# Gathered-row cumulative sum per batch, followed by a matrix product

A Trainium2 kernel in Tile, and a series of changes to it. Each change is traced through the code, then its result is given.

The kernel splits the 16 batches of 2048 indices into 256 tiles of 128 rows, handled as 128 groups of two. Pool gathers the rows into `g32`, ACT casts them to fp16 in `g16`, and TensorE multiplies them by the triangular mask `ut` into a `pa` bank, which gives the running sums inside a tile in transposed form. VectorE adds the last column of the previous tile and writes `cst`; TensorE multiplies that by `w16` into `pb`, ACT copies it to `ob`, and SP stores it. The indices are first turned to one per partition by a TensorE transpose against `ident`. Everything runs in one critical section in which hand-counted semaphores (`s_g`, `s_c`, `s_a`, `s_d`, `s_b`, `s_e`, `s_o`) order both the data and the reuse of each buffer ring.

## The reference

~~~python
import numpy as np
def setup_inputs():
    B, S, N, D = (16, 4096, 2048, 512)
    return {'x': np.random.randn(B, S, D).astype(np.float32), 'indices': np.sort(np.stack([np.random.choice(S, N, replace=False) for _ in range(B)]), axis=1).astype(np.int64), 'w': np.random.randn(D, D).astype(np.float32)}
def reference(x, indices, w):
    B, S, D = x.shape
    N = indices.shape[1]
    b_idx = np.arange(B)[:, None]
    gathered = x[b_idx, indices, :].copy()
    cs = np.cumsum(gathered, axis=1)
    return np.matmul(cs, w).astype(np.float32)
import numpy as _np_drawn
_drawn = setup_inputs
def setup_inputs():
    _np_drawn.random.seed(137565180)
    return _drawn()
~~~

## The kernel

This version passes the check below.

~~~python
from contextlib import ExitStack
import concourse.bass as bass
import concourse.tile as tile
from concourse import bass_utils, mybir
from concourse._compat import with_exitstack
P = 128
FP32 = mybir.dt.float32
FP16 = mybir.dt.float16
U32 = mybir.dt.uint32
class Lane:
    def __init__(self, eng):
        self.eng = eng
        self.seen = {}
    def need(self, sem, value):
        if value > 0 and self.seen.get(sem.num, 0) < value:
            self.eng.wait_ge(sem, value)
            self.seen[sem.num] = value
@with_exitstack
def kernel_body(
    ctx: ExitStack,
    tc: tile.TileContext,
    x: bass.AP,
    indices: bass.AP,
    w: bass.AP,
    out: bass.AP,
):
    nc = tc.nc
    B, S, D = x.shape
    N = indices.shape[1]
    R = 2
    Q = P // R
    DC = D // P
    NT = N // P
    T = B * NT
    G = T // R
    GB = NT // R
    KI = T // P
    FIRST = R
    NG = 16
    NH = 3
    NA = 4
    NB = 2
    NC = 4
    NO = 8
    AH = 2
    assert D == 512 and N % (R * P) == 0 and T % P == 0
    x_flat = x.rearrange("b s d -> (b s) d")
    const = ctx.enter_context(tc.tile_pool(name="const", bufs=1))
    ps = ctx.enter_context(tc.tile_pool(name="ps", bufs=1, space=bass.MemoryType.PSUM))
    idx_first = const.tile([P, FIRST, 2], U32)
    idx64 = const.tile([P, KI, 2 * P], U32)
    idxf = const.tile([P, KI, P], FP32)
    idxg = const.tile([P, KI, P], U32)
    w32 = const.tile([P, DC, D], FP32)
    w16 = const.tile([P, DC, D], FP16)
    ut = const.tile([P, R, Q], FP16)
    ident = const.tile([P, P], FP32)
    g32 = [const.tile([P, R, D], FP32, name=f"g32_{i}") for i in range(NG // R)]
    g16 = [const.tile([P, R, D], FP16, name=f"g16_{i}") for i in range(NH)]
    cst = [const.tile([P, DC, R, P], FP16, name=f"cst{i}") for i in range(NC)]
    ob = [const.tile([P, R, D], FP32, name=f"ob{i}") for i in range(NO)]
    pa = [ps.tile([P, DC, R, Q], FP32, name=f"pa{i}") for i in range(NA)]
    pb = [ps.tile([P, R, D], FP32, name=f"pb{i}") for i in range(NB)]
    ctx.enter_context(tc.tile_critical(no_gpsimd_drain=False))
    def sem(name):
        return tc.alloc_semaphore(name)
    s_first, s_w, s_ut, s_wc, s_if, s_pt, s_prep = (
        sem(f"s_{n}") for n in ("first", "w", "ut", "wc", "if", "pt", "prep")
    )
    s_idx = [sem(f"s_idx{k}") for k in range(KI)]
    s_g = [sem(f"s_g{i}") for i in range(NG)]
    s_o = [sem(f"s_o{i}") for i in range(NO)]
    s_c = sem("s_c")
    s_a = sem("s_a")
    s_d = sem("s_d")
    s_b = sem("s_b")
    s_e = sem("s_e")
    pool, pe, dve, act, sp = (
        Lane(e) for e in (nc.gpsimd, nc.tensor, nc.vector, nc.scalar, nc.sync)
    )
    def gather(t):
        g, r = divmod(t, R)
        pool.need(s_c, g + 1 - NG // R)
        if t < FIRST:
            pool.need(s_first, 16)
            ap = idx_first[:, t, 0:1]
        else:
            pool.need(s_prep, t // P + 1)
            ap = idxg[:, t // P, t % P : t % P + 1]
        nc.gpsimd.indirect_dma_start(
            out=g32[g % (NG // R)][:, r, :],
            out_offset=None,
            in_=x_flat,
            in_offset=bass.IndirectOffsetOnAxis(ap=ap, axis=0),
            element_offset=(t // NT) * S * D,
        ).then_inc(s_g[t % NG], 16)
    def cast(g):
        for t in range(R * g, R * g + R):
            act.need(s_g[t % NG], 16 * (t // NG + 1))
        act.need(s_a, R * (g - NH + 1))
        nc.scalar.copy(out=g16[g % NH][:], in_=g32[g % (NG // R)][:]).then_inc(s_c, 1)
    def sums(t):
        g, r = divmod(t, R)
        pe.need(s_c, g + 1)
        pe.need(s_ut, 4)
        pe.need(s_d, t - NA + 1)
        for c in range(DC):
            mm = nc.tensor.matmul(
                out=pa[t % NA][:, c],
                lhsT=g16[g % NH][:, r, c * P : (c + 1) * P],
                rhs=ut[:],
                start=(c == 0),
                stop=(c == DC - 1),
            )
        mm.then_inc(s_a, 1)
    def carry(t):
        g, r = divmod(t, R)
        dve.need(s_b, R * (g - NC + 1))
        dve.need(s_a, t + 1)
        dst = cst[g % NC][:, :, :, r * Q : (r + 1) * Q]
        if t % NT == 0:
            nc.vector.tensor_copy(out=dst, in_=pa[t % NA][:]).then_inc(s_d, 1)
            return
        e = (r - 1) % R
        last = cst[(t - 1) // R % NC][:, :, R - 1, e * Q + Q - 1 : e * Q + Q]
        dve.need(s_d, t)
        nc.vector.tensor_tensor(
            out=dst,
            in0=pa[t % NA][:],
            in1=last.unsqueeze(2).broadcast_to([P, DC, R, Q]),
            op=mybir.AluOpType.add,
        ).then_inc(s_d, 1)
    def project(g, j):
        pe.need(s_wc, 1)
        pe.need(s_d, R * (g + 1))
        pe.need(s_e, g - NB + 1)
        for c in range(DC):
            mm = nc.tensor.matmul(
                out=pb[g % NB][:, j],
                lhsT=cst[g % NC][:, c, j, :],
                rhs=w16[:, c, :],
                start=(c == 0),
                stop=(c == DC - 1),
            )
        mm.then_inc(s_b, 1)
    def drain(g):
        act.need(s_o[g % NO], 16 * (g // NO))
        act.need(s_b, R * (g + 1))
        nc.scalar.copy(out=ob[g % NO][:], in_=pb[g % NB][:]).then_inc(s_e, 1)
    def store(g):
        b, h = divmod(g, GB)
        dst = out[b, h * R * P : (h + 1) * R * P, :].rearrange("(p j) d -> p j d", j=R)
        sp.need(s_e, g + 1)
        nc.sync.dma_start(out=dst, in_=ob[g % NO][:]).then_inc(s_o[g % NO], 16)
    with nc.allow_non_contiguous_dma(reason="a few indices, one per partition"):
        nc.sync.dma_start(
            out=idx_first[:],
            in_=indices[0, 0 : FIRST * P].bitcast(U32).rearrange("(t p w) -> p t w", p=P, w=2),
        ).then_inc(s_first, 16)
    idx_rows = indices.bitcast(U32).rearrange("b (t q) -> (b t) q", q=2 * P)
    for k in range(KI):
        nc.sync.dma_start(
            out=idx64[:, k, :], in_=idx_rows[k * P : (k + 1) * P, :]
        ).then_inc(s_idx[k], 16)
    nc.sync.dma_start(out=w32[:], in_=w.rearrange("(c p) d -> p c d", p=P)).then_inc(s_w, 16)
    for g in range(G):
        store(g)
    for g in range(G - NO, G):
        sp.need(s_o[g % NO], 16 * (g // NO + 1))
    nc.gpsimd.memset(ident[:], 1.0).then_inc(s_ut, 1)
    nc.gpsimd.memset(ut[:], 1.0).then_inc(s_ut, 1)
    pool.need(s_ut, 2)
    nc.gpsimd.affine_select(
        out=ident[:],
        in_=ident[:],
        compare_op=mybir.AluOpType.is_equal,
        fill=0.0,
        base=0,
        pattern=[[-1, P]],
        channel_multiplier=1,
    ).then_inc(s_ut, 1)
    nc.gpsimd.affine_select(
        out=ut[:],
        in_=ut[:],
        compare_op=mybir.AluOpType.is_ge,
        fill=0.0,
        base=0,
        pattern=[[1, R], [R, Q]],
        channel_multiplier=-1,
    ).then_inc(s_ut, 1)
    for t in range(T):
        gather(t)
    for k in range(KI):
        dve.need(s_idx[k], 16)
        nc.vector.tensor_copy(out=idxf[:, k, :], in_=idx64[:, k, 0::2]).then_inc(s_if, 1)
    for k in range(KI):
        pe.need(s_ut, 3)
        pe.need(s_if, k + 1)
        nc.tensor.transpose(
            out=pb[k % NB][:, 0, :P], in_=idxf[:, k, :], identity=ident[:]
        ).then_inc(s_pt, 1)
    for k in range(KI):
        dve.need(s_pt, k + 1)
        nc.vector.tensor_copy(out=idxg[:, k, :], in_=pb[k % NB][:, 0, :P]).then_inc(s_prep, 1)
    for t in range(T):
        carry(t)
    for t in range(R * AH):
        sums(t)
    pe.need(s_prep, KI)
    for g in range(G):
        for j in range(R):
            t = R * (g + AH) + j
            if t < T:
                sums(t)
            project(g, j)
    cast(0)
    act.need(s_w, 16)
    nc.scalar.copy(out=w16[:], in_=w32[:]).then_inc(s_wc, 1)
    for g in range(1, AH + 1):
        cast(g)
    for g in range(G):
        if g + AH + 1 < G:
            cast(g + AH + 1)
        drain(g)
_INS = ['x', 'indices', 'w']
_OUTS = [((16, 2048, 512), 'float32')]
def kernel(**inputs):
    import numpy as _np
    import concourse.bacc as _bacc
    import concourse.tile as _tile
    from concourse import mybir as _mybir
    from concourse.bass_utils import run_bass_kernel_spmd as _run
    nc = _bacc.Bacc("TRN2", target_bir_lowering=False, num_devices=1)
    arrays, args = {}, []
    for name in _INS:
        a = _np.ascontiguousarray(inputs[name])
        if a.dtype.kind in "iu":
            a = a.astype(_np.int64)
        arrays[f"in_{name}_dram"] = a
        args.append(nc.dram_tensor(f"in_{name}_dram", a.shape, _mybir.dt.from_np(a.dtype), kind="ExternalInput").ap())
    for i, (shape, dtype) in enumerate(_OUTS):
        dt = _mybir.dt.from_np(_np.dtype(dtype))
        args.append(nc.dram_tensor(f"out_{i}_dram", shape, dt, kind="ExternalOutput").ap())
    with _tile.TileContext(nc) as tc:
        kernel_body(tc, *args)
    r = _run(nc, [arrays], core_ids=[0])
    got = tuple(r.results[0][f"out_{i}_dram"] for i in range(len(_OUTS)))
    return got[0]
~~~

## The check

Each version is built for the chip and then run in the instruction-level simulator with its race detector on. The run must end, and the outputs must be finite and agree with the reference within bounds. A version can fail by a data race (a PSUM bank conflict among them), a semaphore race, a deadlock, NaN or inf, wrong values, a read of memory that it has not written, or a refusal by the build. The simulator fills memory that was never written with NaN and refuses most reads of bytes that still belong to an earlier tile. Tile gives a tile its slot at its first write; tiles of one tag take their slots in the order in which the code first writes them, while other ready work may be reordered; a deadlock over slots is found when the kernel is built.

## Change 1, to the kernel above

~~~diff
--- before.py
+++ after.py
@@ -61,7 +61,7 @@
     ob = [const.tile([P, R, D], FP32, name=f"ob{i}") for i in range(NO)]
     pa = [ps.tile([P, DC, R, Q], FP32, name=f"pa{i}") for i in range(NA)]
     pb = [ps.tile([P, R, D], FP32, name=f"pb{i}") for i in range(NB)]
-    ctx.enter_context(tc.tile_critical(no_gpsimd_drain=False))
+    ctx.enter_context(tc.tile_critical(no_gpsimd_drain=True))
     def sem(name):
         return tc.alloc_semaphore(name)
     s_first, s_w, s_ut, s_wc, s_if, s_pt, s_prep = (
~~~

The change sets `no_gpsimd_drain` to True in the `tile_critical` call, so the section no longer ends with its own GpSimd drain. Two things are to be checked: whether every gather issued on the Pool queue has completed, through waits on `s_g`, before the section ends, and whether the last waits of SP on `s_o` cover all work still in flight at that point.

Each of the 256 calls of `gather(t)` adds 16 to `s_g[t % NG]`, so each of the 16 semaphores ends at 256. `cast(g)` runs on ACT for all 128 groups and waits with `act.need(s_g[t % NG], 16 * (t // NG + 1))` for both of its gathers; for t = 255 that asks 256 of `s_g[15]`. Gather t waits for `s_c` at g - 7, so gather t - 16 has been cast and no two gathers in flight share a semaphore. The two memsets and two `affine_select` calls are counted on `s_ut`, and `sums` waits for 4. Every Pool result is therefore collected by another engine.

`store(127)` waits for `s_e` at 128, which needs `drain(127)`, which needs `s_b` at 256, hence every projection, carry, sum and cast. The last eight waits of SP ask each `s_o` for `16 * (g // NO + 1)`, that is 256, the sum of its 16 stores. All 128 stores have landed by then, and nothing remains for a closing GpSimd drain to collect.

Verdict: it passes the check.

Result: the version passed the check.

## Change 2, on top of change 1

~~~diff
--- before.py
+++ after.py
@@ -37,11 +37,12 @@
     KI = T // P
     FIRST = R
     NG = 16
-    NH = 3
+    NH = 4
     NA = 4
     NB = 2
     NC = 4
     NO = 8
+    LOOP = 4
     AH = 2
     assert D == 512 and N % (R * P) == 0 and T % P == 0
     x_flat = x.rearrange("b s d -> (b s) d")
@@ -99,11 +100,14 @@
             act.need(s_g[t % NG], 16 * (t // NG + 1))
         act.need(s_a, R * (g - NH + 1))
         nc.scalar.copy(out=g16[g % NH][:], in_=g32[g % (NG // R)][:]).then_inc(s_c, 1)
-    def sums(t):
+    def sums(t, first=0):
         g, r = divmod(t, R)
-        pe.need(s_c, g + 1)
-        pe.need(s_ut, 4)
-        pe.need(s_d, t - NA + 1)
+        if isinstance(first, int):
+            pe.need(s_c, g + 1)
+            pe.need(s_ut, 4)
+            pe.need(s_d, t - NA + 1)
+        elif r == 0:
+            nc.tensor.wait_ge(s_c, first + (g + 1))
         for c in range(DC):
             mm = nc.tensor.matmul(
                 out=pa[t % NA][:, c],
@@ -130,10 +134,14 @@
             in1=last.unsqueeze(2).broadcast_to([P, DC, R, Q]),
             op=mybir.AluOpType.add,
         ).then_inc(s_d, 1)
-    def project(g, j):
-        pe.need(s_wc, 1)
-        pe.need(s_d, R * (g + 1))
-        pe.need(s_e, g - NB + 1)
+    def project(g, j, first=0):
+        if isinstance(first, int):
+            pe.need(s_wc, 1)
+            pe.need(s_d, R * (g + 1))
+            pe.need(s_e, g - NB + 1)
+        elif j == 0:
+            nc.tensor.wait_ge(s_d, R * first + R * (g + 1))
+            nc.tensor.wait_ge(s_e, first + (g - NB + 1))
         for c in range(DC):
             mm = nc.tensor.matmul(
                 out=pb[g % NB][:, j],
@@ -190,6 +198,7 @@
     ).then_inc(s_ut, 1)
     for t in range(T):
         gather(t)
+    nc.gpsimd.drain()
     for k in range(KI):
         dve.need(s_idx[k], 16)
         nc.vector.tensor_copy(out=idxf[:, k, :], in_=idx64[:, k, 0::2]).then_inc(s_if, 1)
@@ -204,15 +213,21 @@
         nc.vector.tensor_copy(out=idxg[:, k, :], in_=pb[k % NB][:, 0, :P]).then_inc(s_prep, 1)
     for t in range(T):
         carry(t)
+    def step(g, first=0):
+        for j in range(R):
+            project(g, j, first)
+            if not isinstance(first, int) or g + AH < G:
+                sums(R * (g + AH) + j, first)
     for t in range(R * AH):
         sums(t)
     pe.need(s_prep, KI)
-    for g in range(G):
-        for j in range(R):
-            t = R * (g + AH) + j
-            if t < T:
-                sums(t)
-            project(g, j)
+    for g in range(LOOP):
+        step(g)
+    with nc.tensor.Fori(LOOP, G - LOOP, LOOP) as first:
+        for g in range(LOOP):
+            step(g, first)
+    for g in range(G - LOOP, G):
+        step(g)
     cast(0)
     act.need(s_w, 16)
     nc.scalar.copy(out=w16[:], in_=w32[:]).then_inc(s_wc, 1)
~~~

The change rolls most TensorE steps into a `Fori` loop with fewer waits, issues `project` before `sums`, sets `NH` to 4, and adds a GpSimd drain. Two things are to be checked: whether the waits kept in the loop cover each reuse of `pa` and `pb`, and whether the slots of `g16`, `cst`, `pa` and `pb` named in the loop body are right on every pass.

`first` takes 4, 8, up to 120, thirty passes, and body index g stands for group first + g. At j = 0 `project` waits for `s_d` at 2(first + g + 1) and `s_e` at first + g - 1: both carries of its group, and the drain of the group that last held `pb[g % NB]`. `sums` keeps only `s_c` at first + g + 3. It refills the `pa` banks of tiles 2(first + g) and the next, whose carries bring `s_d` to 2(first + g) + 2, the very value that the `project` issued ahead of it on TensorE has waited for. `s_ut` and `s_wc` were waited for before the loop. Each reuse is covered.

The body fixes `g16[g % NH]`, `cst[g % NC]`, `pa[t % NA]` and `pb[g % NB]` with sizes 4, 4, 4 and 2. `first` is a multiple of 4 and moves t by a multiple of 8, so every pass names the slots that the unrolled `cast`, `carry` and `drain` use. The trips add up: 4 + 120 + 4 groups. The new GpSimd drain stands behind the last gather and holds back no data.

Verdict: it passes the check.

Result: the version passed the check.

## Change 3, on top of change 2

~~~diff
--- before.py
+++ after.py
@@ -37,10 +37,12 @@
     KI = T // P
     FIRST = R
     NG = 16
-    NH = 4
+    NH = 3
     NA = 4
     NB = 2
     NC = 4
+    SPLIT = 16
+    CUT = 120
     NO = 8
     LOOP = 4
     AH = 2
@@ -72,6 +74,7 @@
     s_g = [sem(f"s_g{i}") for i in range(NG)]
     s_o = [sem(f"s_o{i}") for i in range(NO)]
     s_c = sem("s_c")
+    s_o2 = sem("s_half")
     s_a = sem("s_a")
     s_d = sem("s_d")
     s_b = sem("s_b")
@@ -153,13 +156,20 @@
         mm.then_inc(s_b, 1)
     def drain(g):
         act.need(s_o[g % NO], 16 * (g // NO))
+        if (g - NO) % SPLIT == 0:
+            act.need(s_o2, 16 * max(0, (g - NO) // SPLIT + 1))
         act.need(s_b, R * (g + 1))
         nc.scalar.copy(out=ob[g % NO][:], in_=pb[g % NB][:]).then_inc(s_e, 1)
     def store(g):
         b, h = divmod(g, GB)
         dst = out[b, h * R * P : (h + 1) * R * P, :].rearrange("(p j) d -> p j d", j=R)
         sp.need(s_e, g + 1)
-        nc.sync.dma_start(out=dst, in_=ob[g % NO][:]).then_inc(s_o[g % NO], 16)
+        src = ob[g % NO]
+        if g % SPLIT:
+            nc.sync.dma_start(out=dst, in_=src[:]).then_inc(s_o[g % NO], 16)
+        else:
+            nc.sync.dma_start(out=dst[:CUT], in_=src[:CUT]).then_inc(s_o[g % NO], 16)
+            nc.sync.dma_start(out=dst[CUT:], in_=src[CUT:]).then_inc(s_o2, 16)
     with nc.allow_non_contiguous_dma(reason="a few indices, one per partition"):
         nc.sync.dma_start(
             out=idx_first[:],
@@ -175,6 +185,7 @@
         store(g)
     for g in range(G - NO, G):
         sp.need(s_o[g % NO], 16 * (g // NO + 1))
+    sp.need(s_o2, 16 * ((G - 1) // SPLIT + 1))
     nc.gpsimd.memset(ident[:], 1.0).then_inc(s_ut, 1)
     nc.gpsimd.memset(ut[:], 1.0).then_inc(s_ut, 1)
     pool.need(s_ut, 2)
~~~

The change sets `NH` to 3 and splits the store of every sixteenth group at partition 120 into two DMAs, the second counted on `s_half`. Two things are to be checked: whether `drain` waits for both parts before it overwrites an `ob` buffer, and whether the `g16` slot that `sums` reads on each pass of the `Fori` loop is the one `cast` filled for that group.

Groups 0, 16, up to 112 are split, and all use `ob[0]`. The next writers of that buffer are `drain(8)`, `drain(24)`, up to `drain(120)`, where `(g - NO) % SPLIT == 0` holds and the wait on `s_o2` asks 16, 32, up to 128, besides the wait on `s_o[0]`. Both parts are waited for.

The loop body names its `g16` slot from the body index, while `first` moves by 4, which is no multiple of `NH` = 3. In the pass with `first` = 4, body step 0 calls `sums` with t = 4 and 5 and so reads `g16[2]` for tiles 12 and 13; `cast(6)` put that group in `g16[0]`.

`cast(8)` writes `g16[2]` after waiting for `s_a` at 12, which counts tiles 0 to 11. Ahead of it on ACT, `drain(4)` waited for `s_b` at 10, so TensorE is known to be through the second projection of group 4. The matmuls of tile 13 stand behind that projection, so the write is unordered against their read of `g16[2]`. Group 6 is also summed from group 5's rows, but outputs are compared only after the run, and the race comes during it.

Verdict: it fails with a data race.

Result: the version failed with a data race.

~~~text
RaceCondition: Single-core race (core 0)
WRITE(g16_2_79) without proper synchronization with prior op READ(g16_2_79) which is PE instruction #95, but this WRITE is only synchronized with PE instructions through #94.
Prior Instruction I-2286 :  PE Matmult out=[dt.float32@pa1_93_set:[[512, 128], [1, 128]]] in=[dt.float16@ut_67_set:[[128, 128], [1, 128]], dt.float16@g16_2_79_set+512:[[1024, 128], [1, 128]]] start_tensor_calc=True stop_tensor_calc=False tile_size=(128, 128) tile_position=(0, 0) 
Current Instruction I-2467 : ACT TensorCopy wait:S[s_a]>=12 out=[dt.float16@g16_2_79_set:[[1024, 128], [1, 1024]]] in=[dt.float32@g32_0_69_set:[[1024, 128], [1, 1024]]]  update:S[s_c]++1
~~~

## Change 4, to the kernel above

~~~diff
--- before.py
+++ after.py
@@ -167,9 +167,7 @@
         store(g)
     for g in range(G - NO, G):
         sp.need(s_o[g % NO], 16 * (g // NO + 1))
-    nc.gpsimd.memset(ident[:], 1.0).then_inc(s_ut, 1)
-    nc.gpsimd.memset(ut[:], 1.0).then_inc(s_ut, 1)
-    pool.need(s_ut, 2)
+    nc.gpsimd.memset(ident[:], 1.0)
     nc.gpsimd.affine_select(
         out=ident[:],
         in_=ident[:],
@@ -179,6 +177,7 @@
         pattern=[[-1, P]],
         channel_multiplier=1,
     ).then_inc(s_ut, 1)
+    nc.gpsimd.memset(ut[:], 1.0)
     nc.gpsimd.affine_select(
         out=ut[:],
         in_=ut[:],
@@ -194,7 +193,7 @@
         dve.need(s_idx[k], 16)
         nc.vector.tensor_copy(out=idxf[:, k, :], in_=idx64[:, k, 0::2]).then_inc(s_if, 1)
     for k in range(KI):
-        pe.need(s_ut, 3)
+        pe.need(s_ut, 1)
         pe.need(s_if, k + 1)
         nc.tensor.transpose(
             out=pb[k % NB][:, 0, :P], in_=idxf[:, k, :], identity=ident[:]
~~~

The change drops the increments of the two memsets and the Pool wait between them and the `affine_select` calls, moves the `ut` memset, and lowers the transpose's wait on `s_ut` to 1. Two things are to be checked: whether each `affine_select` is ordered after the memset it reads, and whether `s_ut` reaches every value that its waiters, `sums` included, ask for.

The Pool queue now opens with `nc.gpsimd.memset(ident[:], 1.0)`, which increments nothing, followed directly by the `affine_select` with `in_=ident[:]`. The line `pool.need(s_ut, 2)` is gone, so the select waits for nothing. The Trainium skill, "GPSIMD Engine Reference", states that consecutive Pool instructions are not a barrier between the Q7 cores and that completion gates only what waits on the semaphore. The select's read of `ident` is therefore unordered against the memset's write: a data race. Each core serves the same 16 partitions in both instructions, and the page's hazard concerns another core's partitions, so for this pair it is the detector's rule that is broken. The `ut` pair has the same gap, later on the queue.

`s_ut` now receives two increments, one per select. The transposes ask 1 and get it from the select on `ident`; `sums` still asks 4, so TensorE would stall for ever in `sums(0)`. That second fault comes later, because `sums(0)` stands behind transposes that need the select on `ident`, where the race already lies.

Verdict: it fails with a data race.

Result: the version failed with a data race.

~~~text
RaceCondition: Single-core race (core 0)
READ(ident_68) without proper synchronization with prior op WRITE(ident_68) which is Pool instruction #5, but this READ is only synchronized with Pool instructions through #4.
Prior Instruction I-368 :  PL Memset out=[dt.float32@ident_68_set:[[128, 128], [1, 128]]] mode=Const constant=1065353216 
Current Instruction I-369 :  PL TensorScalarAffineSelect out=[dt.float32@ident_68_set:[[128, 128], [1, 128]]] in=[R[Pool_zero], dt.float32@ident_68_set:[[128, 128], [1, 128]]] base=0 pattern=[[-1, 128]] channel_multiplier=1 compare_op=AluOpType.is_equal fill_value=nan  update:S[s_ut]++1
~~~

## Change 5, on top of change 2

~~~diff
--- before.py
+++ after.py
@@ -41,6 +41,8 @@
     NA = 4
     NB = 2
     NC = 4
+    SPLIT = 16
+    CUT = 120
     NO = 8
     LOOP = 4
     AH = 2
@@ -72,6 +74,7 @@
     s_g = [sem(f"s_g{i}") for i in range(NG)]
     s_o = [sem(f"s_o{i}") for i in range(NO)]
     s_c = sem("s_c")
+    s_o2 = sem("s_half")
     s_a = sem("s_a")
     s_d = sem("s_d")
     s_b = sem("s_b")
@@ -153,13 +156,20 @@
         mm.then_inc(s_b, 1)
     def drain(g):
         act.need(s_o[g % NO], 16 * (g // NO))
+        if (g - NO) % SPLIT == 0:
+            act.need(s_o2, 16 * max(0, (g - NO) // SPLIT + 1))
         act.need(s_b, R * (g + 1))
         nc.scalar.copy(out=ob[g % NO][:], in_=pb[g % NB][:]).then_inc(s_e, 1)
     def store(g):
         b, h = divmod(g, GB)
         dst = out[b, h * R * P : (h + 1) * R * P, :].rearrange("(p j) d -> p j d", j=R)
         sp.need(s_e, g + 1)
-        nc.sync.dma_start(out=dst, in_=ob[g % NO][:]).then_inc(s_o[g % NO], 16)
+        src = ob[g % NO]
+        if g % SPLIT:
+            nc.sync.dma_start(out=dst, in_=src[:]).then_inc(s_o[g % NO], 16)
+        else:
+            nc.sync.dma_start(out=dst[:CUT], in_=src[:CUT]).then_inc(s_o[g % NO], 16)
+            nc.sync.dma_start(out=dst[CUT:], in_=src[CUT:]).then_inc(s_o2, 16)
     with nc.allow_non_contiguous_dma(reason="a few indices, one per partition"):
         nc.sync.dma_start(
             out=idx_first[:],
@@ -175,6 +185,7 @@
         store(g)
     for g in range(G - NO, G):
         sp.need(s_o[g % NO], 16 * (g // NO + 1))
+    sp.need(s_o2, 16 * ((G - 1) // SPLIT + 1))
     nc.gpsimd.memset(ident[:], 1.0).then_inc(s_ut, 1)
     nc.gpsimd.memset(ut[:], 1.0).then_inc(s_ut, 1)
     pool.need(s_ut, 2)
~~~

The change splits the store of every sixteenth group at partition 120 into two DMAs, the second counted on `s_half`, and adds waits for that semaphore. Two things are to be checked: whether `drain` waits for both parts of a split store before it overwrites that `ob` buffer, and whether the final SP waits cover the last increment of `s_half` and every partition of `out`.

The split groups are 0, 16, up to 112, eight in all, and each uses `ob[0]`. Its first part adds 16 to `s_o[0]`, its second 16 to `s_o2`. The next writer of `ob[0]` is `drain(g)` with g = 8, 24, up to 120, exactly where `(g - NO) % SPLIT == 0`. There `s_o2` is asked for 16, 32, up to 128, one step per split store so far, and `s_o[0]` for `16 * (g // NO)`. Each split store comes after the drain that waited for the preceding one, so a single second part is in flight on `s_o2`. Both parts have landed before the overwrite.

At the end SP asks each `s_o` for 256. `s_o[0]` gets that from eight whole stores and eight first parts. `s_o2` is asked for `16 * ((G - 1) // SPLIT + 1)`, which is 128, its eight increments of 16. `dst` and `src` are cut alike at 120, so 120 and 8 partitions make up all 128, and both parts follow `sp.need(s_e, g + 1)`. All of `out` is written and waited for.

Verdict: it passes the check.

Result: the version passed the check.
